# A change to a kernel

A Trainium2 kernel in raw Bass. Each change is traced through the code before it is run; then its result is given, and at the end why.

## The inputs

From the reference program:

~~~python
D_MODEL = 1024
BATCH = 1
SEQ = 256
DEPTH = 2
HEAD_DIM = 64
H_GDN = (3 * D_MODEL) // (8 * HEAD_DIM)
H_MOBA = D_MODEL // (4 * HEAD_DIM)
H_MLSTM = D_MODEL // HEAD_DIM - H_GDN - H_MOBA
W_GDN = H_GDN * HEAD_DIM
W_MOBA = H_MOBA * HEAD_DIM
W_MLSTM = H_MLSTM * HEAD_DIM
MIX_WIDTH = W_GDN + W_MOBA + W_MLSTM
CONV_WIDTH = 4
GDN_CHUNK = 64
MLSTM_CHUNK = 64
MOBA_BLOCK = 256
MOBA_TOPK = 3
MOBA_Q_BLOCK = 128
D_FF = 2816
N_SUB = 3
ALPHA = (2 * DEPTH) ** 0.25
BETA_INIT = (8 * DEPTH) ** -0.25
ADA_INIT = 0.1
LN_EPS = 1e-5
NORM_EPS = 1e-6
IN_SIZES = [3 * W_GDN, H_GDN, H_GDN, W_GDN,
            3 * W_MOBA,
            2 * W_MLSTM, W_MLSTM, H_MLSTM, H_MLSTM, W_MLSTM]
IN_SPLITS = [int(s) for s in np.cumsum(IN_SIZES)[:-1]]
D_IN = int(sum(IN_SIZES))
GRID_W = 64
CTX_LEN = 256
N_MIXERS = 4
Q_BLOCK = 128
ROPE_BASE = 10000.0
EPS = 1e-6
F32 = jnp.float32
MLA_HEADS = 16
MLA_Q_RANK = 384
MLA_KV_RANK = 256
MLA_NOPE = 64
MLA_ROPE = 32
MLA_V = 64
GLA_HEADS = 4
def setup_inputs(seed=0):
    out = dict(first_inputs(seed))
    for name, value in second_inputs(seed + 1).items():
        if name != "x":
            out[name + "_2"] = value
    return out
def setup_inputs(seed=0):
    import zlib
    import numpy as np
    out = dict(_drawn_inputs(seed))
    spreads = {}
    factors = {'ada_b': 3.015,
     'gdn_norm': 8.0,
     'mlstm_i_bias': 8.0,
     'mlstm_norm': 7.971,
     'ada_b_2': 2.808,
     'norm_g_2': 2.798,
     'mla_q_norm_2': 8.0,
     'mla_w_uq_2': 3.043,
     'mla_kv_norm_2': 8.0,
     'gla_b_gf_2': 7.374,
     'gla_b_gb_2': 8.0,
     'gla_o_norm_2': 5.885}
    for name, (base, spread) in spreads.items():
        noise = np.random.default_rng([zlib.crc32(name.encode()), seed]).standard_normal(out[name].shape)
        drawn = base * np.exp(spread * noise) if base else spread * noise
        out[name] = __import__('jax').numpy.asarray(drawn.astype(out[name].dtype))
    for name, factor in factors.items():
        out[name] = (out[name] * factor).astype(out[name].dtype)
    return out
~~~

## The kernel

This version passes the check below. Parts that the changes do not touch are left out, as marked.

~~~python
from contextlib import ExitStack
import numpy as np
import concourse.bass as bass
from concourse import mybir
ALU = mybir.AluOpType
ACT = mybir.ActivationFunctionType
AX = mybir.AxisListType
F32 = mybir.dt.float32
F32R = mybir.dt.float32r
P = 128
T = 256
D = 1024
# ... lines 13 to 38 left out
FFN_ORDER = [c for p in range(FT // 2 + 1) for c in
             ((("w13", 2 * p), ("w13", 2 * p + 1)) if p < FT // 2 else ()) + ((("w2", p - 1),) if p else ())]
# ... lines 41 to 55 left out
for _name, _n in [("ident", 128), ("ones", 256), ("blk", 128), ("pairs64", 6 * 64), ("halves", 448),
# ... lines 57 to 65 left out
    def named(self, *key):
        self.count += 1
        if key:
            assert key not in self.found, key
            self.found[key] = (self.semaphore.name, self.count)
def build(nc, stream, cond_in, cols_in, tab_in, wg_in, xt_in, ct_in, out, marks):
    found, order = {}, []
    with ExitStack() as ctx:
# ... lines 74 to 104 left out
        PS = ctx.enter_context(nc.psum_tensor("ps", [P, 8, 512], F32))
        tensor_done, scalar_done = sem("tensor_done"), sem("scalar_done")
        vector_done = sem("vector_done")
# ... lines 108 to 113 left out
        def step(*key):
            return marks[key][1] if marks else 1
        def step_of(*key):
            return (signals[marks[key][0]], marks[key][1]) if marks else (vector_done, 1)
# ... lines 118 to 125 left out
        def bank(b, lo=0, hi=512):
            return PS[:, b, lo:hi]
        def banks(b, n):
            return PS[:, :, :].rearrange("p b n -> p (b n)")[:, b * 512:b * 512 + n]
        def W(at, n):
            return wk[:, at:at + n]
# ... lines 132 to 137 left out
        def tiles(ap, n):
            return ap.rearrange("p (t n) -> p t n", n=n)
        def over(ap, k):
            return ap.unsqueeze(1).to_broadcast([ap.shape[0], k, ap.shape[1]])
        def each(ap, n):
            return ap.unsqueeze(2).to_broadcast([ap.shape[0], ap.shape[1], n])
        wg = tab[:, TAB["neg_t"][0]:TAB["neg_t"][0] + 1024]
        ident = table("ident")
        ones = table("ones", 0, 128)
        blk = table("blk")
        XS = slice(T, 2 * T)
        CS = slice(0, T)
        ff_ax, ff_res, ff_cen, ff_sq = [W(SCR + 2048 * i, 2048) for i in range(4)]
        ff_rstd = W(SCR + 8192, 256)
        ff_sil = [W(SCR + 8448 + 256 * i, 256) for i in range(2)]
        ff_h = W(SCR + 8960 + 8 * T, T)
        def whi(m, c):
            place = (c + (m == 3)) % HALVES
            return tiles(whi_wk[:, place, :], 256) if place < 3 else whi_xa[:, :, 0:T]
        def of_ffn(l, f, c):
            kind, i = FFN_ORDER[c]
            return found["chunk_no", kind, l, f, i][1]
        qkv = tiles(W(QKV, 3840), 256)
        mqk = tiles(W(MQK, 1024), 256)
        zg, og = res[:, 0:3, CS], res[:, 3:6, CS]
        vt = tiles(W(VT, 1280), 640)
# ... lines 164 to 170 stand in the diff
        g_x = g_dt[:, 0:768]
        g0 = SCR + 7680
        g_kb = tiles(W(g0, 768), 256)
        g_eg, g_kg, g_qd, g_kd = [tiles(W(g0 + 768 + 384 * i, 384), 128) for i in range(4)]
        g_ekd = g_kd
        g_vb = qkv[:, 6:9]
        g_vbt = tiles(W(g0 + 2304, 768), 384)
        g_kdt = W(g0 + 3072, 384)
        g_vn = tiles(W(QKV + 1536, 768), 384)
        g_r1, g_s = W(g0, 384), W(g0 + 384, 192)
        o_sq, o_rstd = W(SCR, 768), W(SCR + 768, 768)
        m_s, m_pt = tiles(W(NEW, 1536), 384), tiles(W(NEW + 1536, 1536), 384)
        l_w = tiles(W(SCR + 3072, 2304), 384)
        l_em, l_h = W(SCR + 5376, 768), W(NEW + 3072, 768)
        l_sq, l_rstd = W(NEW, 768), W(NEW + 768, 768)
        nm8, sm8 = small[:, 0:8], small[:, 8:16]
        glast = small[:, 16:19]
        rkeep = small[:, 20:21]
        rcoef = small[:, 22:24]
        rs_c = W(23040, 256)
        cond2 = W(13824, 2048)
        sq2, xn2 = W(0, 4096), W(4096, 4096)
# ... lines 193 to 244 left out
        def _(eng):
# ... lines 246 to 248 left out
            def mm(o, l, r, start, stop, free=False):
                last[0] = nc.tensor.matmul(o, l, r, start=start, stop=stop, skip_group_check=free)
# ... lines 251 to 277 left out
            def ffn(l, f):
# ... lines 279 to 286 left out
                for p in range(12):
                    if p < FT // 2:
                        for j in (2 * p, 2 * p + 1):
                            hi, lo = take_halves("w13", l, f, j)
# ... lines 291 to 293 left out
                            if j == 0:
                                for k in range(KT):
                                    eng.wait_ge(*step_of("xh", m, k))
# ... lines 297 to 377 left out
            def mixer(l):
# ... lines 379 to 402 left out
                def project_first(both):
                    hi, lo = both
                    for k in range(KT):
                        eng.wait_ge(*step_of("xh", m, k))
# ... lines 407 to 427 left out
                def part(name):
# ... lines 429 to 431 left out
                    if s >= 2:
                        eng.wait_ge(*step_of("fread", m, s - 2))
# ... lines 434 to 451 left out
                    elif kind == "ms":
                        h = int(what)
                        o = beside(s)
                        eng.wait_ge(*step_of("fread", m, 3))
# ... lines 456 to 463 left out
                    elif kind == "mo":
                        eng.wait_ge(*step_of("fread", m, 5))
# ... lines 466 to 487 left out
                        for n in range(2):
                            for st in range(2):
                                for h in pair:
                                    o = half(bank(0, 256 * n, 256 * n + 256), h)
                                    lhs = ones[:, 0:64] if n else vt[:, st, 256 + 64 * h:256 + 64 * h + 64]
                                    if st == 0:
                                        mm(o, lhs, l_w[:, h, 0:256], True, False, free=True)
                                    else:
                                        mm(o[:, P:T], lhs, l_w[:, h, 256:384], False, True, free=True)
                    last[0].then_inc(tensor_done, 1)
                    done.named("beside", m, s)
                def fill(n):
                    for name in BESIDE[at["n"]:at["n"] + n]:
                        part(name)
                    at["n"] += n
                for i, ch in enumerate(WIN_FIRST):
                    both = weight_halves(i, ch)
                    if i == 0:
                        project_first(both)
                    else:
                        for t in range(2):
# ... lines 509 to 526 stand in the diff
                for at_row, row, first in ((0, ROW_B, r_beta), (768, ROW_A, r_cs)):
                    for h in range(6):
                        mm(half(banks(4, 1536)[:, at_row + 256 * (h // 2):at_row + 256 * (h // 2) + 256], h),
                           each(ident[:, row + h:row + h + 1], 64)[:, 0, :], first, True, True, free=True)
                last[0].then_inc(tensor_done, 1)
                done.named("pairs", m)
                fill(1)
                eng.wait_ge(vector_done, step("colt", m))
                for h in range(6):
                    mm(banks(1, 1536)[:, 256 * h:256 * h + 256], each(ident[:, h:h + 1], 128)[:, 0, :], r_cs, True, True)
                last[0].then_inc(tensor_done, 1)
                done.named("gb", m)
                fill(1)
                eng.wait_ge(vector_done, step("kb", m))
                eng.wait_ge(vector_done, step("gb_read", m))
                K, Q = qkv[:, 3:6], qkv[:, 0:3]
                for h in [0, 2, 4, 1, 3, 5]:
                    if h == 1:
                        row_tile(1)
                    for c in range(2):
                        u = 2 * h + c
                        mm(banks(1, 1536)[:, P * u:P * u + P], head(K, h, c), head(g_kb, h, c), True, True)
# ... lines 549 to 551 left out
                for h in [0, 2, 4, 1, 3, 5]:
                    if h == 1:
                        row_tile(1)
                    for c in range(2):
                        u = 2 * h + c
                        mm(banks(4, 1536)[:, P * u:P * u + P], head(K, h, c), head(Q, h, c), True, True)
                last[0].then_inc(tensor_done, 1)
                done.named("qk", m)
                fill(2)
# ... lines 561 to 581 left out
                for li in range(1, 6):
                    for g in range(2):
                        eng.wait_ge(*step_of("t", m, li, g))
# ... lines 585 to 589 left out
                    fill(2)
# ... lines 591 to 602 left out
                    fill(2)
# ... lines 604 to 609 left out
                fill(2)
# ... lines 611 to 615 left out
                fill(2)
# ... lines 617 to 624 left out
                fill(2)
# ... lines 626 to 631 left out
                fill(2)
# ... lines 633 to 640 left out
                fill(2)
# ... lines 642 to 646 left out
                fill(1)
                eng.wait_ge(vector_done, step("vn1s", m))
                for h in range(6):
                    for c in range(2):
                        o = banks(4, 1024)[64 * (h % 2):64 * (h % 2) + 64, 256 * (h // 2) + P * c:256 * (h // 2) + P * c + P]
# ... lines 652 to 657 left out
                fill(2)
                eng.wait_ge(scalar_done, step("oa_sq", m))
                for t in range(3):
                    mm(banks(2, 1024)[:, 256 * t:256 * t + 256], blk, tiles(o_sq, 256)[:, t], True, True)
                last[0].then_inc(tensor_done, 1)
                done.named("oa_sum", m)
                fill(len(BESIDE) - 1 - at["n"])
# ... lines 665 to 675 left out
                fill(1)
# ... lines 677 to 679 left out
                for t in range(3):
                    mm(banks(6, 1024)[:, 256 * t:256 * t + 256], blk, tiles(l_h, 256)[:, t], True, True)
# ... lines 682 to 685 left out
                for t in range(3):
                    mm(banks(4, 1024)[:, 256 * t:256 * t + 256], blk, tiles(l_sq, 256)[:, t], True, True)
# ... lines 688 to 701 left out
            def mla():
# ... lines 703 to 745 left out
                def kv_read(g, i):
                    eng.wait_ge(*step_of("kv_read", g, i, 0))
                    if i < 2:
                        eng.wait_ge(*step_of("kv_read", g, i, 1))
                def queries(h):
# ... lines 751 to 754 left out
                    if h == 0:
                        eng.wait_ge(*step_of("in2_read", m, 8))
                    elif h == 1:
                        eng.wait_ge(*step_of("in2_read", m, 12))
# ... lines 759 to 782 left out
                def turned(h):
# ... lines 784 to 794 left out
                    for q in range(2):
                        for k in range(4):
                            at = 256 * k + P * q
                            turn(banks(6, 1024)[:, at:at + P], p_h[h % 2][:, 512 + 512 * q + P * k:512 + 512 * q + P * k + P])
# ... lines 799 to 819 left out
                for i in range(3):
# ... lines 821 to 827 left out
                    if i == 0:
                        for t in range(KT):
                            eng.wait_ge(*step_of("sqx", t // 4))
# ... lines 831 to 845 left out
                for i in range(3, 7):
# ... lines 847 to 852 left out
                    for n in (2 * i, 2 * i + 1):
                        if n == 12:
                            queries(0)
                        if n >= 6:
                            eng.wait_ge(*step_of("in2_read", m, n - 6))
# ... lines 858 to 875 left out
                for n in range(8, 14):
                    eng.wait_ge(*step_of("in2_read", m, n))
# ... lines 878 to 955 left out
            def gla():
# ... lines 957 to 967 left out
                def unit(cols_of, both, second):
                    u = at["u"]
                    b = where(u)
                    if freed(u) >= 0:
                        eng.wait_ge(*step_of("in2_read", m, freed(u)))
# ... lines 973 to 991 left out
                def gate_unit(both, t, second):
                    u, (hi, lo), at_t = at["u"], both, slice(P * t, P * t + P)
                    o = bank(where(u), 0, 256)
                    eng.wait_ge(*step_of("in2_read", m, freed(u)))
# ... lines 996 to 1015 left out
                def values(w, tp, second):
                    u = at["u"]
                    eng.wait_ge(*step_of("in2_read", m, freed(u)))
# ... lines 1019 to 1028 left out
                def gates(d):
                    eng.wait_ge(gates_in, 16)
                    eng.wait_ge(*step_of("in2_read", m, 0))
# ... lines 1032 to 1037 left out
                def pairs(li):
                    if li < 0:
                        eng.wait_ge(*step_of("in2_read", m, 8))
                        eng.wait_ge(*step_of("in2_read", m, 4))
# ... lines 1042 to 1061 left out
                def turned_keys(d):
                    eng.wait_ge(vector_done, step("kd", d))
                    eng.wait_ge(*step_of("in2_read", m, 4))
                    eng.wait_ge(*step_of("in2_read", m, 5))
# ... lines 1066 to 1093 left out
                for u in range(10, 18):
                    eng.wait_ge(*step_of("in2_read", m, u))
                for d in range(2):
                    for h in range(4):
                        o = banks(2 * d, 1024)[:, 256 * h:256 * h + 256]
# ... lines 1099 to 1111 left out
                for h in range(4):
                    for dvh in range(2):
                        lo = 256 * h + P * dvh
                        for t in range(2):
                            o = banks(0, 2048)[:, 2 * lo + P * t:2 * lo + P * t + P]
# ... lines 1117 to 1125 left out
                eng.wait_ge(*step_of("in2_read", m, 19))
                for h in range(4):
                    for dvh in range(2):
                        mm(banks(4, 1024)[:, 256 * h:256 * h + 256], ones, tiles(a_sq, 256)[:, 2 * h + dvh], dvh == 0, dvh == 1)
# ... lines 1130 to 1177 left out
        def _(eng):
            eng.dma_start(cond[:, :], cond_in[0:1, 0:D].partition_broadcast(P)).then_inc(cond_landed, 16)
            mid = found["chunk_no", "w13", 1, 1, 4][1]
            wg_after = found["chunk_no", "gla_in", 0][1]
            rows = 0
            for n, tag in enumerate(order):
                if tag == ("rounded",):
                    continue
                if n >= RING:
                    eng.wait_ge(*step_of("chunk", n - RING))
# ... lines 1188 to 1210 left out
        def _(eng):
# ... lines 1212 to 1226 left out
            def whole(m, c):
                n = of_ffn(m // 3, (m % 3) // 2, c)
                if c >= HALVES:
                    eng.wait_ge(*step_of("chunk", of_ffn(m // 3, (m % 3) // 2, c - HALVES)))
                elif m == 3:
                    eng.wait_ge(*step_of("chunk", of_ffn(0, 1, (29, 30, 31, 32)[c])))
                elif m:
                    eng.wait_ge(tensor_done, step("oa" if c < 3 else "acc", m - 1))
                eng.wait_ge(landed[n % RING], loads(n))
                act(whi(m, c), tiles(ring[:, n % RING, :], 256), ACT.Copy, "whole", m, c).then_inc(scalar_done, 1)
            def win_high(m, i):
                n = found["chunk_no", "win", m // 3, SPLIT_WIN[i]][1]
                eng.wait_ge(landed[n % RING], loads(n))
                eng.wait_ge(*step_of("chunk", n + 1 - RING))
                act(low[:, (n + 1) % RING, :], ring[:, n % RING, :], ACT.Copy, "wround", m, i).then_inc(scalar_done, 1)
# ... lines 1242 to 1254 left out
            def modulate():
                m, x = 0, aux[:, 0, :]
                whole(m, 0)
                eng.wait_ge(tokens_in, 16)
                eng.wait_ge(vector_done, step("aux", m))
                highs(m, res[:, :, XS], x[:, 0:8], mod[:, 0, 0:8], range(4))
                tokens(m, res[:, :, XS], x[:, 0:8], mod[:, 0, 0:8])
                whole(m, 1)
                whole(m, 2)
                whole(m, 3)
            def context(half):
                x = tiles(aux[:, 0, 0:32], 2)
                md = tiles(mod[:, 6 % 4, :], 2)
                eng.wait_ge(vector_done, step("aux", 6))
                for t in range(4 * half, 4 * half + 4):
                    eng.wait_ge(vector_done, step("xnc", half))
                    act(xa[:, t, CS], tiles(xn2, 512)[:, t, CS], ACT.Identity, "xc6", t, scale=x[:, t, 1:2], bias=md[:, t, 1:2]).then_inc(scalar_done, 1)
            def norm(m):
                to_ffn = m < 5 and m % 3
                if m == 5:
                    one_table()
                    eng.wait_ge(tensor_done, step("ms2c"))
                    log_mean(rs_c[:, :], bank(7, 256, 512), D, EPS)
                    root(rs_c[:, :], "rsc")
                if m % 3 != 1 and m < 5:
                    one_table()
                if to_ffn:
# ... lines 1282 to 1288 stand in the diff
                    act(ff_sq[:, 512 * q:512 * q + 512], ff_cen[:, 512 * q:512 * q + 512], ACT.Square, "sq", m, q).then_inc(scalar_done, 1)
                if m == 5:
                    context(0)
                eng.wait_ge(tensor_done, step("var", m))
                log_mean(ff_rstd, bank(5, 0, 256), D, LN_EPS, "ve", m)
                root(ff_rstd, "rstd", m)
                if m == 5:
                    context(1)
                    return
                co = aux[:, (m + 1) % 2, :]
                for t in range(4):
                    eng.wait_ge(vector_done, step("xn0", m, t) if t < 2 else step("xn", m, 1))
# ... lines 1301 to 1311 stand in the diff
                affine(m, res[:, :, XS], tiles(ff_cen, 256), cols[:, g0_:g0_ + 8], cols[:, b0_:b0_ + 8], range(4, 8), "normed", m)
            def ffn(l, f):
                m = 3 * l + 2 * f
                if m == 0:
                    modulate()
                eng.wait_ge(scalar_done, done.count)
                act(tiles(ff_ax, 256), res[:, :, XS], ACT.Copy, "ax", m, scale=ALPHA).then_inc(scalar_done, 1)
                for c, (kind, j) in enumerate(FFN_ORDER):
                    if kind == "w13":
                        eng.wait_ge(tensor_done, step("ab", m, j))
                        if j >= 2:
                            eng.wait_ge(vector_done, step("hf", m, j - 2))
# ... lines 1324 to 1329 stand in the diff
                        eng.wait_ge(tokens_in, 32)
                        act(tiles(ff_cen, 256), res[:, :, CS], ACT.Square, "sqc").then_inc(scalar_done, 1)
                norm(m)
            def mixer(l):
                m = 3 * l + 1
                at = {"n": 0}
                def gate_or_copy(t, src, *key):
                    if t < 12:
                        act(zg[:, t - 9], src, ACT.Silu, *key).then_inc(scalar_done, 1)
                    elif t < 16:
                        act(mqk[:, t - 12], src, ACT.Copy, *key).then_inc(scalar_done, 1)
                    else:
                        act(og[:, t - 22], src, ACT.Sigmoid, *key).then_inc(scalar_done, 1)
                def silu(t):
                    y = qkv[:, t if t < 9 else t - 7]
                    eng.wait_ge(vector_done, step("conv", m, t))
                    act(y, y, ACT.Silu, "silu", m, t).then_inc(scalar_done, 1)
                def part(s):
                    name = BESIDE[s]
                    kind = name.rstrip("0123456789.")
                    what = name[len(kind):]
                    key = ("fread", m, s)
# ... lines 1352 to 1381 left out
                        found["mo", m, p] = found[key]
                    elif kind == "lm":
                        p = int(what)
                        eng.wait_ge(tensor_done, step("beside", m, s))
                        act(l_em[:, 256 * p:256 * p + 256], beside(s, 256), ACT.Exp, *key).then_inc(scalar_done, 1)
                        found["em", m, p] = found[key]
                    elif kind == "lb":
                        h = int(what)
                        eng.wait_ge(*step_of("fread", m, s))
                        for st, u in ((0, slice(0, 256)), (1, slice(256, 384))):
                            act(l_w[:, h, u], l_w[:, h, u], ACT.Exp, *(("lexp", m, h) if st else ()),
                                bias=colt[:, st, ROW_I + h:ROW_I + h + 1]).then_inc(scalar_done, 1)
                def fill(n):
                    for s in range(at["n"], at["n"] + n):
                        part(s)
                    at["n"] += n
                eng.wait_ge(tensor_done, step("proj", m, 0))
                gate_or_copy(24, bank(1, 0, 256), "proj_read_a", m, 0)
                eng.wait_ge(vector_done, step("rab", m))
                act(r_ln, r_ab, ACT.Exp, scale=-1.0).then_inc(scalar_done, 1)
                eng.wait_ge(scalar_done, done.count)
                act(r_beta[32:64, :], r_u[32:64, :], ACT.Exp, "rbe", m).then_inc(scalar_done, 1)
# ... lines 1404 to 1410 stand in the diff
                        win_high(m, 5)
                    if t == 3:
                        win_high(m, 6)
                eng.wait_ge(scalar_done, done.count)
                act(g_sq, W(QKV, 1536), ACT.Square, "l2sq", m).then_inc(scalar_done, 1)
                one_table()
                eng.wait_ge(tensor_done, step("l2", m))
                log_mean(g_tt, banks(1, 1536), 1, EPS, "l2e", m)
                root(g_tt, "ri", m)
                win_high(m, 7)
                eng.wait_ge(tensor_done, step("proj", m, 5))
                gate_or_copy(9, bank(6, 256, 512), "proj_read_a", m, 5)
                silu(6)
                silu(7)
                silu(8)
                win_high(m, 8)
                fill(2)
                eng.wait_ge(tensor_done, step("pairs", m))
                eng.wait_ge(vector_done, step("kb", m))
                cs = tiles(banks(4, 1536)[:, 768:1536], 256)
                act(g_eg, cs[:, :, P:T], ACT.Exp, "eg", m).then_inc(scalar_done, 1)
                for t in range(3):
                    act(g_ekd[:, t, :], cs[:, t, 0:P], ACT.Exp, *(("ekd", m) if t == 2 else ()),
                        scale=-1.0, bias=glast[:, t:t + 1]).then_inc(scalar_done, 1)
                fill(1)
# ... lines 1436 to 1440 left out
                fill(3)
# ... lines 1442 to 1448 left out
                fill(20)
# ... lines 1450 to 1454 left out
                fill(11)
                eng.wait_ge(tensor_done, step("oa", m))
                act(o_sq, banks(4, 768), ACT.Square, "oa_sq", m).then_inc(scalar_done, 1)
                fill(4)
                one_table()
                eng.wait_ge(tensor_done, step("oa_sum", m))
                log_mean(o_rstd, banks(2, 768), HD, EPS)
                root(o_rstd, "oa_r", m)
                fill(len(BESIDE) - at["n"])
# ... lines 1464 to 1466 left out
                log_mean(l_rstd, banks(4, 768), HD, EPS)
# ... lines 1468 to 1471 left out
            def mla():
# ... lines 1473 to 1475 left out
                affine(5, res[:, :, XS], tiles(ff_cen, 256), cols[:, g0_:g0_ + 8], cols[:, b0_:b0_ + 8], range(0, 4), "normed", 5)
# ... lines 1477 to 1513 left out
                def pt_copy(h):
# ... lines 1515 to 1517 left out
                    act(pt_h[h % 2][:, 0:1024], banks(5, 1024), ACT.Copy, "pt_a", h).then_inc(scalar_done, 1)
# ... lines 1519 to 1536 left out
                def out_high(ch):
                    n = found["chunk_no", "wout2", 0, ch][1]
                    eng.wait_ge(landed[n % RING], loads(n))
                    eng.wait_ge(*step_of("chunk", n + 1 - RING))
# ... lines 1541 to 1558 left out
            def gla():
# ... lines 1560 to 1583 left out
                def high(*tag):
                    n = found[("chunk_no",) + tag][1]
                    eng.wait_ge(landed[n % RING], loads(n))
                    eng.wait_ge(*step_of("chunk", n + 1 - RING))
# ... lines 1588 to 1607 left out
                def turned(d):
                    eng.wait_ge(tensor_done, step("akdt", d))
                    act(a_kdt[d], banks(4, 1024), ACT.Copy, "akdts", d).then_inc(scalar_done, 1)
# ... lines 1611 to 1658 left out
                for d in range(2):
                    eng.wait_ge(tensor_done, step("ast", d))
                    eng.wait_ge(tensor_done, step("ast", 1))
                    act(a_st[:, 4 * d:4 * d + 4, :], tiles(banks(2 * d, 1024), 256), ACT.Copy, "ast_read", d).then_inc(scalar_done, 1)
# ... lines 1663 to 1672 left out
                act(a_sq, banks(0, 2048), ACT.Square, "aosq").then_inc(scalar_done, 1)
# ... lines 1674 to 1677 left out
                log_mean(a_rs, banks(4, 1024), 256, EPS)
# ... lines 1679 to 1710 left out
        def _(eng):
# ... lines 1712 to 1771 left out
            def win_low(m, i):
                n = found["chunk_no", "win", m // 3, SPLIT_WIN[i]][1]
                eng.wait_ge(scalar_done, step("wround", m, i))
                tt(low[:, n % RING, :], ring[:, n % RING, :], low[:, (n + 1) % RING, :].bitcast(F32), SUB, "wlow", m, i).then_inc(vector_done, 1)
            def lows(m, c, part=None):
                n = of_ffn(m // 3, (m % 3) // 2, c)
                eng.wait_ge(scalar_done, step("whole", m, c))
# ... lines 1779 to 1786 left out
                for t in range(KT):
                    eng.wait_ge(scalar_done, step("xh" if t < 4 else "xg", m, t))
                    tt(xlo[:, t, :], xa[:, t, XS], xhi[:, t, :].bitcast(F32), SUB, "xl", m, t).then_inc(vector_done, 1)
            def highs(m, i, scale, bias):
                eng.wait_ge(vector_done, done.count)
                for t in range(4, KT):
                    ts(xhi[:, t, :], i[:, t], scale[:, t:t + 1], MUL, bias[:, t:t + 1], ADD, "xh", m, t).then_inc(vector_done, 1)
            def modulate():
                m, x = 0, aux[:, 0, :]
                highs(m, res[:, :, XS], x[:, 0:8], mod[:, 0, 0:8])
                lows(m, 0)
                affine(xa[:, :, XS], res[:, :, XS], x[:, 0:8], mod[:, 0, 0:8], range(4))
                low_tokens(m)
                lows(m, 1)
                lows(m, 2)
            def context(half):
                hs = slice(4 * half, 4 * half + 4)
                eng.wait_ge(scalar_done, step("rsc"))
                tt(tiles(xn2, 512)[:, hs, CS], res[:, hs, CS], over(rs_c[:, :], 4), MUL, "xnc", half).then_inc(vector_done, 1)
            def norm(m):
                g = aux[:, m % 2, 8:16]
                to_ffn = m < 5 and m % 3
# ... lines 1809 to 1815 stand in the diff
                eng.wait_ge(tensor_done, step("accb", m, 0))
                eng.wait_ge(scalar_done, step("ax", m))
                eng.wait_ge(vector_done, done.count)
                for t in range(KT):
                    eng.wait_ge(tensor_done, step("accb", m, t // 2))
                    stt(tiles(ff_res, 256)[:, t], bank(t // 2, 256 * (t % 2), 256 * (t % 2) + 256), g[:, t:t + 1],
                        tiles(ff_ax, 256)[:, t], MUL, ADD, "res", m, t).then_inc(vector_done, 1)
                    if t == 3:
                        eng.wait_ge(vector_done, done.count)
                        tt(ff_sq[:, 0:512], ff_res[:, 0:512], ff_res[:, 512:1024], ADD).then_inc(vector_done, 1)
                    if t == 5:
                        eng.wait_ge(vector_done, done.count)
                        tt(ff_sq[:, 0:512], ff_sq[:, 0:512], ff_res[:, 1024:1536], ADD, "fold", m).then_inc(vector_done, 1)
                eng.wait_ge(tensor_done, step("mu", m))
                eng.wait_ge(vector_done, done.count)
                cen = tiles(ff_cen, 256)
                for q in range(4):
                    hs = slice(2 * q, 2 * q + 2)
                    stt(cen[:, hs], over(bank(4, 0, 256), 2), -1.0 / D, tiles(ff_res, 256)[:, hs], MUL, ADD, "cen", m, q).then_inc(vector_done, 1)
                for q in range(2, 4):
                    eng.wait_ge(scalar_done, step("sq", m, q))
                    tt(ff_sq[:, 512 * q:512 * q + 256], ff_sq[:, 512 * q:512 * q + 256], ff_sq[:, 512 * q + 256:512 * q + 512], ADD, "sqfold", m, q).then_inc(vector_done, 1)
# ... lines 1838 to 1848 left out
                if m == 5:
                    context(1)
                eng.wait_ge(scalar_done, step("rstd", m))
                for t in range(2):
                    tt(cen[:, t], cen[:, t], ff_rstd, MUL, "xn0", m, t).then_inc(vector_done, 1)
                found["xn", m, 0] = found["xn0", m, 1]
                for q in range(1, 4):
                    hs = slice(2 * q, 2 * q + 2)
                    tt(cen[:, hs], cen[:, hs], over(ff_rstd, 2), MUL, "xn", m, q).then_inc(vector_done, 1)
                if to_ffn:
                    highs(m + 1, cen, co[:, 16:24], co[:, 24:32])
                    affine(xa[:, :, XS], cen, co[:, 16:24], co[:, 24:32], range(4))
                    low_tokens(m + 1)
                    if m == 2:
                        lows(m + 1, 1, 1)
                    lows(m + 1, 2)
                elif m < 5:
                    highs(m + 1, cen, co[:, 16:24], co[:, 24:32])
                    affine(xa[:, :, XS], cen, co[:, 16:24], co[:, 24:32], range(4))
                    low_tokens(m + 1)
                    win_low(m + 1, 2)
                else:
# ... lines 1871 to 1877 stand in the diff
                    modulate()
                for c, (kind, j) in enumerate(FFN_ORDER):
                    if kind == "w13":
                        eng.wait_ge(scalar_done, step("sil", m, j))
                        eng.wait_ge(vector_done, done.count)
                        tt(ff_h, ff_sil[j % 2], bank(4 + j % 3, 256, 512), MUL, "hf", m, j).then_inc(vector_done, 1)
                        if j >= 4:
                            eng.wait_ge(tensor_done, step("down", m, j - 4))
                        eng.wait_ge(vector_done, done.count)
                        copy(hhi[:, j % 4, :], ff_h).then_inc(vector_done, 1)
                        eng.wait_ge(vector_done, done.count)
# ... lines 1889 to 1894 stand in the diff
                        eng.wait_ge(scalar_done, step("sqc"))
                        tt(ff_cen[:, 0:1024], ff_cen[:, 0:1024], ff_cen[:, 1024:2048], ADD).then_inc(vector_done, 1)
                        eng.wait_ge(vector_done, done.count)
                        tt(ff_cen[:, 0:512], ff_cen[:, 0:512], ff_cen[:, 512:1024], ADD, "sqcf").then_inc(vector_done, 1)
                    if kind == "w13" and j % 2:
                        for ch in ada_of(m, j // 2):
                            mod_part(m + 1, ch)
                        if j == 19:
                            modulation(m + 1)
                    elif kind == "w13" and late_ada(m, j // 2):
                        mod_part(m, late_ada(m, j // 2))
                norm(m)
            def mixer(l):
                m = 3 * l + 1
                at = {"n": 0}
                def conv(t, src, *key):
                    y = qkv[:, t if t < 9 else t - 7]
                    def cw(tap):
                        return col("gconv", 36 * l + 9 * tap + t) if t < 9 else col("mconv", 24 * l + 6 * tap + t - 16)
                    eng.wait_ge(vector_done, done.count)
                    ts(y, src, cw(3), MUL).then_inc(vector_done, 1)
                    for back in (1, 2):
# ... lines 1917 to 1973 left out
                def fill(n):
                    for s in range(at["n"], at["n"] + n):
                        part(s)
                        if BESIDE[s] in AFTER_MS:
                            normalise(AFTER_MS[BESIDE[s]])
                        if s in MOD_AT:
                            mod_half(m + 1, *MOD_AT[s])
                            if MOD_AT[s] == (GATE - 1, 1):
                                modulation(m + 1)
                    at["n"] += n
                def rows():
                    eng.wait_ge(scalar_done, step("rln", m))
                    eng.wait_ge(vector_done, done.count)
                    stt(r_ln, r_u, 0.0, r_ln, ALU.max, ADD).then_inc(vector_done, 1)
                    ts(rcoef[:, 1:2], rcoef[:, 0:1], -1.0, MUL).then_inc(vector_done, 1)
                    eng.wait_ge(vector_done, done.count)
                    ts(r_ln, r_ln, rcoef[:, 1:2], MUL).then_inc(vector_done, 1)
                    onesrow = table("ones")
                    eng.wait_ge(vector_done, done.count)
                    do(v.tensor_tensor_scan(r_cs[:, 0:P], onesrow[:, 0:P], r_ln[:, 0:P], 0.0, MUL, ADD)).then_inc(vector_done, 1)
                    eng.wait_ge(vector_done, done.count)
                    ts(rkeep, r_cs[:, P - 1:P], col("row_keep"), MUL).then_inc(vector_done, 1)
                    eng.wait_ge(vector_done, done.count)
                    do(v.tensor_tensor_scan(r_cs[:, P:T], onesrow[:, 0:P], r_ln[:, P:T], rkeep, MUL, ADD)).then_inc(vector_done, 1)
                    eng.wait_ge(vector_done, done.count)
                    ts(r_rw, r_cs, -1.0, MUL).then_inc(vector_done, 1)
                    I = slice(ROW_I, ROW_I + 32)
                    copy(r_nm, r_cs).then_inc(vector_done, 1)
                    eng.wait_ge(vector_done, done.count)
                    copy(r_nm[I, :], r_cs[ROW_F:ROW_F + 32, :]).then_inc(vector_done, 1)
                    eng.wait_ge(vector_done, done.count)
                    tt(r_rw[I, :], r_u[I, :], r_nm[I, :], SUB).then_inc(vector_done, 1)
                    eng.wait_ge(vector_done, done.count)
                    do(v.tensor_tensor_scan(r_max, r_rw, r_rw, 0.0, ALU.max, ALU.max)).then_inc(vector_done, 1)
                    eng.wait_ge(vector_done, done.count)
                    stt(r_nm, r_max, -1.0, r_nm, MUL, SUB).then_inc(vector_done, 1)
                    B = slice(ROW_B, ROW_B + 32)
                    ts(r_beta[B, :], r_beta[B, :], 1.0, ADD).then_inc(vector_done, 1)
                    eng.wait_ge(vector_done, done.count)
                    do(v.reciprocal(r_beta[B, :], r_beta[B, :]), "rows", m).then_inc(vector_done, 1)
                if l == 0:
# ... lines 2015 to 2022 stand in the diff
                        ts(r_beta, r_u, 0.0, MUL).then_inc(vector_done, 1)
                        stt(r_ab, r_u, -1.0, r_u, MUL, ALU.max, "rab", m).then_inc(vector_done, 1)
                        win_low(m, 3)
                        continue
                    for t in ((2 * ch, 2 * ch + 1) if ch < 4 else (8,)):
                        conv(t, bank(1 + i, 256 * (t % 2), 256 * (t % 2) + 256), *(("proj_read", m, i) if t % 2 or t == 8 else ()))
                    if ch < 2:
                        win_low(m, 4 + ch)
                    if ch == 2:
                        rows()
                        win_low(m, 6)
                win_low(m, 7)
                eng.wait_ge(scalar_done, step("ri", m))
                eng.wait_ge(vector_done, done.count)
                tt(W(QKV, 1536), W(QKV, 1536), g_tt, MUL).then_inc(vector_done, 1)
                eng.wait_ge(tensor_done, step("pairs", m))
                eng.wait_ge(vector_done, done.count)
                copy(W(COLT, 256), bank(1, 0, 256), "colt", m).then_inc(vector_done, 1)
                copy(glast, tiles(banks(4, 1536)[:, 768:1536], 256)[:, :, P - 1], "glast", m).then_inc(vector_done, 1)
                tt(g_kb, qkv[:, 3:6], tiles(banks(4, 768), 256), MUL).then_inc(vector_done, 1)
                eng.wait_ge(scalar_done, step("silu", m, 8))
# ... lines 2044 to 2049 stand in the diff
                tt(g_kg, g_kb[:, :, P:T], g_eg, MUL).then_inc(vector_done, 1)
                stt(g_qd, qkv[:, 0:3, P:T], QS, g_eg, MUL, MUL).then_inc(vector_done, 1)
                tt(g_kd, qkv[:, 3:6, 0:P], g_ekd, MUL, "gdn_in", m).then_inc(vector_done, 1)
                win_low(m, 8)
                eng.wait_ge(tensor_done, step("kk", m))
                eng.wait_ge(scalar_done, step("dt", m))
                eng.wait_ge(vector_done, done.count)
                kk, dt = tiles(banks(1, 1536), 128), tiles(g_dt, 128)
                for b in range(2):
                    hs = slice(64 * b, 64 * b + 64)
                    tt(tiles(g_ap, 64)[hs], kk[hs, :, hs], dt[hs, :, hs], MUL).then_inc(vector_done, 1)
                tt(tiles(g_a21, 64), kk[0:64, :, 64:P], dt[0:64, :, 64:P], MUL, "a21", m).then_inc(vector_done, 1)
                for g in range(2):
                    sl = slice(384 * g, 384 * g + 384)
                    eng.wait_ge(vector_done, done.count)
                    tt(tiles(g_tp[:, sl], 64), tiles(g_ap[:, sl], 64), over(table("halves", 0, 64), 6), MUL).then_inc(vector_done, 1)
                    eng.wait_ge(vector_done, done.count)
                    tt(tiles(g_tp[:, sl], 64), over(table("halves", 384, 64), 6), tiles(g_tp[:, sl], 64), SUB, "t0", m, g).then_inc(vector_done, 1)
                eng.wait_ge(tensor_done, step("qk", m))
                stt(g_att, banks(4, 1536), QS, g_dt, MUL, MUL, "att", m).then_inc(vector_done, 1)
                ts(tiles(g_tt, 128)[64:P, :, 0:64], tiles(g_ap, 64)[64:P], 0.0, MUL, None, None, "zero", m).then_inc(vector_done, 1)
                fill(3)
                for li in range(1, 6):
# ... lines 2073 to 2078 left out
                    fill(2)
# ... lines 2080 to 2087 left out
                    fill(2)
# ... lines 2089 to 2091 left out
                fill(2)
# ... lines 2093 to 2095 left out
                fill(2)
                eng.wait_ge(tensor_done, step("vn0", m))
                copy(g_vn[:, 0, :], bank(1, 0, 384), "vn0s", m).then_inc(vector_done, 1)
                fill(2)
                eng.wait_ge(tensor_done, step("s", m))
                copy(g_s, bank(2, 0, 192), "ss", m).then_inc(vector_done, 1)
                fill(2)
                eng.wait_ge(tensor_done, step("ks", m))
                tt(g_r1, g_vbt[:, 1, :], bank(3, 0, 384), SUB, "r1", m).then_inc(vector_done, 1)
                fill(2)
                eng.wait_ge(tensor_done, step("vn1", m))
                copy(g_vn[:, 1, :], bank(1, 0, 384), "vn1s", m).then_inc(vector_done, 1)
                fill(3)
                fill(4)
                eng.wait_ge(scalar_done, step("oa_r", m))
                tt(o_rstd, banks(4, 768), o_rstd, MUL).then_inc(vector_done, 1)
                eng.wait_ge(vector_done, done.count)
                stt(xa[:, 0:3, CS], tiles(o_rstd, 256), col("gdn_norm", l), zg, MUL, MUL, "oa_done", m).then_inc(vector_done, 1)
                fill(len(BESIDE) - at["n"])
                eng.wait_ge(tensor_done, step("lmu", m))
                eng.wait_ge(vector_done, done.count)
                stt(l_h, banks(6, 768), -1.0 / HD, l_h, MUL, ADD, "lcen", m).then_inc(vector_done, 1)
# ... lines 2118 to 2122 left out
            def mla():
# ... lines 2124 to 2156 left out
                def maxima(h):
# ... lines 2158 to 2162 left out
                    do(v.tensor_reduce(nm[:, 2:4], tiles(banks(3, 1024), 512), AX.X, ALU.max, negate=True)).then_inc(vector_done, 1)
# ... lines 2164 to 2218 left out
            def gla():
# ... lines 2220 to 2324 left out
                for h in range(6):
                    if h < 4:
                        tt(o4[:, h], tiles(banks(0, 2048)[:, 512 * h:512 * h + 512], 256), over(tiles(a_rs, 256)[:, h], 2), MUL, "aon", h).then_inc(vector_done, 1)
                    if 0 < h < 5:
                        eng.wait_ge(vector_done, step("aon", h - 1))
                        for dvh in range(2):
                            k = 2 * h - 2 + dvh
                            eng.wait_ge(*(step_of("in2_read", m, 17 + k) if k else step_of("gate0")))
# ... lines 2333 to 2361 left out
def constant_tables():
# ... lines 2363 to 2369 left out
    put("blk", (i[:, None] // 64 == i[None, :] // 64))
    first = np.stack([(i[:, None] // (2 * s) == i[None, :] // (2 * s)) & (i[:, None] // s % 2 == 0) & (i[None, :] // s % 2 == 1)
                      for s in LEVELS], 1)
    both = [first[:, li] + first[:, li].T for li in range(6)]
# ... lines 2374 to 2427 left out
def chunk_of(tag, a):
    kind = tag[0]
    if kind == "ada":
        m, ch = tag[1:]
# ... lines 2432 to 2434 left out
    if kind == "w13":
# ... lines 2436 to 2441 left out
        l, ch = tag[1:]
# ... lines 2443 to 2505 left out
~~~

## The check

Each version is built for the chip and then run in the instruction-level simulator with its race detector on. The run must end, and the outputs must be finite and agree with the reference within bounds. A version can fail by a data race, a semaphore race, a deadlock, NaN or inf, wrong values, a read of memory that it has not written, or a refusal by the build. The simulator fills memory that was never written with NaN and refuses most reads of bytes that still belong to an earlier tile.

## Change 1, to the kernel above

~~~diff
--- before.py
+++ after.py
@@ -164,7 +164,7 @@
         r_cs, r_rw, r_max, r_nm, r_beta = [W(ROWS + 256 * i, 256) for i in range(5)]
         colt = tiles(W(COLT, 256), 128)
         g_t, g_tt, g_dt, g_at, g_att = [W(SCR + 1536 * i, 1536) for i in range(5)]
-        r_u, r_ab, r_ln = [g_at[:, 256 * i:256 * i + 256] for i in range(3)]
+        r_u, r_ab, r_ln = W(23040, 256), W(23296, 256), r_rw
         g_sq = g_t
         g_t, g_tp = g_t[:, 0:768], g_t[:, 768:1536]
         g_ap, g_a21 = g_at[:, 0:768], g_at[0:64, 768:1536]
@@ -509,18 +509,20 @@
                             project_halves(bank(1 + i, 256 * t, 256 * t + 256), both, ch, t)
                     release()
                     found["proj", m, i] = found["chunk", held[0]]
-                    if i == 4:
-                        for p in range(3):
-                            eng.wait_ge(*step_of("proj_read", m, p))
-                        eng.wait_ge(scalar_done, step("l2sq", m))
-                        for t in range(6):
-                            mm(banks(1, 1536)[:, 256 * t:256 * t + 256], blk, tiles(g_sq, 256)[:, t], True, True)
-                        last[0].then_inc(tensor_done, 1)
-                        done.named("l2", m)
-                fill(2)
+                fill(1)
+                for p in range(3):
+                    eng.wait_ge(*step_of("proj_read", m, p))
+                eng.wait_ge(scalar_done, step("proj_read_a", m, 0))
+                eng.wait_ge(scalar_done, step("l2sq", m))
+                for t in range(6):
+                    mm(banks(1, 1536)[:, 256 * t:256 * t + 256], blk, tiles(g_sq, 256)[:, t], True, True)
+                last[0].then_inc(tensor_done, 1)
+                done.named("l2", m)
+                fill(1)
                 eng.wait_ge(vector_done, step("rows", m))
                 for p in range(3, 6):
                     eng.wait_ge(*step_of("proj_read", m, p))
+                eng.wait_ge(scalar_done, step("proj_read_a", m, 5))
                 eng.wait_ge(scalar_done, step("l2e", m))
                 for t in range(2):
                     turn(bank(1, P * t, P * t + P), r_rw[:, P * t:P * t + P])
@@ -1282,7 +1284,6 @@
                     whole(m + 1, 0)
                     whole(m + 1, 1)
                 elif m < 5:
-                    win_high(m + 1, 0)
                     win_high(m + 1, 1)
                 for q in range(4):
                     eng.wait_ge(vector_done, step("cen", m, q))
@@ -1301,11 +1302,13 @@
                     highs(m + 1, tiles(ff_cen, 256), co[:, 16:24], co[:, 24:32], range(t, t + 1))
                 eng.wait_ge(vector_done, step("xn", m, 3))
                 tokens(m + 1, tiles(ff_cen, 256), co[:, 16:24], co[:, 24:32])
+                if not to_ffn:
+                    win_high(m + 1, 2)
+                    return
                 for c in range(2, 4):
-                    if to_ffn:
-                        whole(m + 1, c)
-                    else:
-                        win_high(m + 1, c)
+                    whole(m + 1, c)
+                normed(m)
+            def normed(m):
                 g0_, b0_ = COLS["ln_g"][0] + 8 * m, COLS["ln_b"][0] + 8 * m
                 affine(m, res[:, :, XS], tiles(ff_cen, 256), cols[:, g0_:g0_ + 8], cols[:, b0_:b0_ + 8], range(0, 4))
                 eng.wait_ge(vector_done, step("xn", m, 3))
@@ -1324,6 +1327,8 @@
                         act(ff_sil[j % 2], bank(4 + j % 3, 0, 256), ACT.Silu, "sil", m, j).then_inc(scalar_done, 1)
                     if c + HALVES < len(FFN_ORDER):
                         whole(m, c + HALVES)
+                    if kind == "w13" and j == 20 and f == 0:
+                        win_high(m + 1, 0)
                     if m == 5 and kind == "w13" and j == 2:
                         conditions(0)
                     if m == 5 and kind == "w13" and j == 15:
@@ -1404,7 +1409,9 @@
                 act(rcoef[:, 0:1], col("row_log", l), ACT.Exp, "rco", m).then_inc(scalar_done, 1)
                 eng.wait_ge(scalar_done, done.count)
                 act(r_ln, r_ln, ACT.Ln, "rln", m, bias=1.0).then_inc(scalar_done, 1)
+                win_high(m, 3)
                 win_high(m, 4)
+                normed(m - 1)
                 for t in range(6):
                     silu(t)
                     if t == 1:
@@ -1809,7 +1816,6 @@
                 if to_ffn:
                     lows(m + 1, 0)
                 elif m < 5:
-                    win_low(m + 1, 0)
                     win_low(m + 1, 1)
                 if m % 3 == 1:
                     lows(m + 1, 1)
@@ -1871,7 +1877,8 @@
                     affine(res[:, :, XS], cen, col("ln_g", 40, 8), col("ln_b", 40, 8), range(4, 8))
                     eng.wait_ge(vector_done, done.count)
                     tt(sq_x[:, 4:8], res[:, 4:8, XS], res[:, 4:8, XS], MUL, "sqx", 1).then_inc(vector_done, 1)
-                eng.wait_ge(scalar_done, step("normed", m))
+                if m % 3:
+                    eng.wait_ge(scalar_done, step("normed", m))
             def ffn(l, f):
                 m = 3 * l + 2 * f
                 if m == 0:
@@ -1889,6 +1896,8 @@
                         tt(hlo[:, j % 4, :], ff_h, hhi[:, j % 4, :].bitcast(F32), SUB, "h", m, j).then_inc(vector_done, 1)
                     if c + 3 < len(FFN_ORDER):
                         lows(m, c + 3)
+                    if kind == "w13" and j == 20 and f == 0:
+                        win_low(m + 1, 0)
                     if kind == "w13" and j == 20 and m in SPLIT_MODS:
                         gate(m)
                     if m == 5 and kind == "w13" and j == 18:
@@ -2015,8 +2024,6 @@
                     eng.wait_ge(tables_in, 16)
                 for i, ch in enumerate(WIN_FIRST):
                     eng.wait_ge(tensor_done, step("proj", m, i))
-                    if ch in (12, 4):
-                        eng.wait_ge(scalar_done, step("proj_read_a", m, i))
                     if ch == 12:
                         ts(r_u, bank(1, 256, 512), col("row_bias", l), ADD, col("row_sign"), MUL, "proj_read", m, i).then_inc(vector_done, 1)
                         eng.wait_ge(vector_done, done.count)
@@ -2044,6 +2051,7 @@
                 tt(g_vb, qkv[:, 6:9], tiles(banks(4, 768), 256), MUL, "kb", m).then_inc(vector_done, 1)
                 fill(3)
                 eng.wait_ge(tensor_done, step("gb", m))
+                eng.wait_ge(scalar_done, step("normed", m - 1))
                 eng.wait_ge(vector_done, done.count)
                 tt(tiles(g_dt, 128), tiles(banks(1, 1536), 128), over(table("neg_t", 0, 128), 12), ADD, "gb_read", m).then_inc(vector_done, 1)
                 eng.wait_ge(scalar_done, step("ekd", m))
~~~

### Trace

1. The diff, hunk by hunk.
   - Aliases: `r_u` and `r_ab` move from `g_at` to W(23040) and W(23296), and `r_ln` becomes `r_rw`.
   - TensorE: the `l2` block (banks 1 to 3) leaves the `i == 4` trip and goes after the loop, between two `fill(1)` calls. Waits on `proj_read_a` 0 and 5 are added.
   - ScalarE `norm`: `win_high(m + 1, 0)` is removed, `win_high(.., 3)` leaves, and the closing affine becomes `normed(m)`, which is skipped when `to_ffn` is false.
   - ScalarE `ffn`: `win_high(m + 1, 0)` is added at j == 20.
   - ScalarE `mixer`: `win_high(m, 3)` and `normed(m - 1)` are added.
   - VectorE `norm`: `win_low(.., 0)` is removed, and the `normed` wait stays only for `m % 3`.
   - VectorE `ffn`: `win_low(m + 1, 0)` is added at j == 20.
   - VectorE `mixer`: the wait on `proj_read_a` for ch 12 and 4 is removed, and a wait on `normed` is added before `gb_read`.

2. Why do `r_u` and `r_ab` move? `ff_cen` is SCR+4096..6144 and `g_at` is SCR+4608..6144. `normed(m - 1)` now reads `ff_cen` inside the mixer, so the old place would have been overwritten under it. The new place shares 23040..23296 with `rs_c`, which ScalarE writes only for m == 5, after mixers 1 and 4. The upper end is 23552. The size of `wk` and other users of that range are left out.

3. Does `r_ln = r_rw` destroy a live value? ScalarE writes Exp and then Ln there, with `eng.wait_ge(scalar_done, done.count)` between. VectorE waits `rln`, forms the decays in place, and scans into `r_cs`. The last reader of `r_ln` is the second scan. `ts(r_rw, r_cs, -1.0, MUL)` follows a wait on `done.count`, so the overwrite comes after that read. TensorE reads `r_rw` only after `rows`.

4. Can the late `normed` read an overwritten `ff_cen`? VectorE writes before the new wait include `glast`, `g_kb` (SCR+7680 and up) and `g_vb` in QKV. `g_t` and `g_tt` end at SCR+3072. `g_x` is SCR+3072..3840. The first overlapping write is `g_dt` (SCR+3072..4608), and the line before it is `eng.wait_ge(scalar_done, step("normed", m - 1))`. `g_ap` and `g_a21` come later on VectorE. The parts of `fill(3)` stand before that wait, and BESIDE is left out. `l_w` overlaps `g_dt`, which must live until `att`, so the early parts can hardly write `l_w`.

5. Is the skipped wait in VectorE `norm` covered? For m = 0 and 3, `m % 3` is 0 and the mixer's wait takes over. For m = 1, 2, 4 and 5 the wait remains. `normed` writes `res[:, :, XS]`, while `zg` and `og` use the CS columns, so those do not overlap.

6. Is there a deadlock through `l2`? TensorE runs six projections, then part 0, and only then `l2`.
   - `l2` waits `proj_read` 0..2, `proj_read_a` 0 and `l2sq`. ScalarE gives `l2sq` after silu(0..5), with `win_high` 5 and 6 on the way.
   - ScalarE runs `win_high(m, 7)` only after `ri`, which needs `l2`. If part 1 uses split 7, it now stands after `l2`, so no cycle closes there.
   - VectorE's `win_low(m, 7)` stands after the loop and waits on ScalarE.
   - `proj_read_a` 5 is issued after `l2` and `win_high` 7, and TensorE asks for it after both fills.

7. Is `win_high(m + 1, 0)` at j == 20 too early? After w13 20 the order holds w13 21, w2 9 and w2 10, then later chunks. The call waits `landed` and chunk n + 1 - RING. RING and the exact stream order are left out. The printed waits guard both slots. `win_low` waits `wround`, which ScalarE issues in the same trip. `win_high(m, 3)` follows `rln`, and VectorE's `win_low(m, 3)` follows `rab`, which `rln` depends on. The order is consistent.

8. What did the removed wait order? At i = 0, ch = 12, both halves of the projection lie in bank 1.
   - ScalarE: `eng.wait_ge(tensor_done, step("proj", m, 0))`, then `gate_or_copy(24, bank(1, 0, 256), "proj_read_a", m, 0)`.
   - VectorE, now: `eng.wait_ge(tensor_done, step("proj", m, i))`, then `ts(r_u, bank(1, 256, 512), ...)`.

   Both wait for the same increment of `tensor_done` and nothing else. The columns are disjoint, but the 2 KiB bank and all four quadrants are the same. The Trainium skill's PSUM page states that ScalarE and VectorE reads of one bank and quadrant at once raise `PSUM_COLLISION`, even at disjoint columns, and that readers mostly get wrong data.

9. Does another line order these two? VectorE's preceding instructions in `norm(0)` no longer wait for `normed`, and that wait concerned earlier ScalarE work anyway. ScalarE waits on `rab` only after its bank read. TensorE's added `eng.wait_ge(scalar_done, step("proj_read_a", m, 0))` orders its own later writes to banks 1 to 3 against ScalarE, not VectorE against ScalarE. The reads stay unordered, and one semaphore step releases them together.

10. The second place is i = 5, ch = 4. VectorE's `conv` of t = 8 reads bank 6, columns 0..256, after `proj` 5. ScalarE's `gate_or_copy(9, bank(6, 256, 512), ...)` also waits only `proj` 5, after `ri`. `ri` depends on `l2`, and `l2` waits `proj_read` 0..2, not 5. This pair is unordered too, though further apart in time. The added TensorE wait again protects only later writes to the bank.

11. Weighing. The aliases, the late `normed` and the moved `l2` close on printed waits, apart from left-out constants. The removed wait was the only order between two engines reading one bank, at bank 1 in the first mixer and again at bank 6. The first is met on every schedule, since one increment releases both reads. What remains open is whether the check counts two reads of one bank as a conflict; the hardware does. The forecast is a PSUM bank conflict between ScalarE and VectorE on bank 1 at m = 1.

Verdict before the run: it fails with a data race (chance of passing: 27 in 100).

### Result

The version failed with a data race.

~~~text
PsumBankConflict: PSUM bank conflict (core 0): Activation READ(ps) and the earlier DVE READ(ps) both use PSUM bank 1, partitions 0-31, and nothing orders them: the earlier instruction is DVE instruction #259 and engine Activation is only synchronized with DVE instructions through #257.
Prior Instruction I-14744 : DVE TensorScalarPtr wait:S[tensor_done]>=39 out=[dt.float32@wk_set+23040:[[23552, 128], [1, 256]]] in=[dt.float32@ps_set+768:[[4096, 128], [1, 256]], dt.float32@cols_set+408:[[463, 128], [1, 1]], dt.float32@cols_set+410:[[463, 128], [1, 1]]] op0=AluOpType.add reverse0=False op1=AluOpType.mult reverse1=False apply_transpose=False is_tensor_scalar_addr=False is_scalar_tensor_tensor=False is_tensor_tensor_scan=False negate_second_output=False  update:S[vector_done]++1
Current Instruction I-12686 : ACT Activation wait:S[tensor_done]>=39 out=[dt.float32@res_set+2560:[[4096, 128], [1, 256]]] in=[dt.float32@ps_set+512:[[4096, 128], [1, 256]], 0, 1, 0] func=ActivationFunctionType.Sigmoid  update:S[scalar_done]++1
~~~

## Trying a fix

Steps 8 and 9 found it: DVE I-14744 and Activation I-12686, both behind `tensor_done` 39, read bank 1, and Activation knows DVE only through #257, not #259. The removed `proj_read_a` wait must return, at ch 12 and at step 10's ch 4, since TensorE's waits cannot order these reads.

~~~diff
--- before.py
+++ after.py
@@ -2025,4 +2025,6 @@
                 for i, ch in enumerate(WIN_FIRST):
                     eng.wait_ge(tensor_done, step("proj", m, i))
+                    if ch in (12, 4):
+                        eng.wait_ge(scalar_done, step("proj_read_a", m, i))
                     if ch == 12:
                         ts(r_u, bank(1, 256, 512), col("row_bias", l), ADD, col("row_sign"), MUL, "proj_read", m, i).then_inc(vector_done, 1)
~~~

VectorE now reads banks 1 and 6 only after ScalarE's read of each. No cycle shows: ScalarE's first read precedes its wait on `rab`, and its second needs `l2`, which asks only for `proj_read` 0 to 2 and `l2sq`, all before `conv` of t = 8. Left open are faults hidden so far: users of 23040 to 23552, early parts writing over `ff_cen`, and the ring order of the moved splits. These rest on left-out lines. Chance of passing: 77 in 100.

The patched version passed the check.

The run confirms that with the restored wait the check passes; the patched version was not run on a chip. The patch cures the fault, and gives up VectorE reading its half of bank 1 or 6 before ScalarE has read the other. TensorE's two `proj_read_a` waits stay, now implied by `proj_read`. No run tested the `ch` 4 wait alone. The forecast's "asks only" is false: `l2` also waits `step("proj_read_a", m, 0)`, which is given earlier.

## Why change 1 failed

The deciding rule: accesses of two engines to one PSUM bank and quadrant must be ordered, reads and disjoint columns included. The message says that nothing orders these two, and the Trainium skill's PSUM page states that two engines may not access one bank and quadrant at once. Before the change, `if ch in (12, 4):` in VectorE's loop guarded both places. That page measured the error and wrong data on trn2, so overlapping reads would harm a chip too.

The trace in hindsight. The forecast was right. Step 8 decided it, with the same pair and bank as the message; step 9 holds in finding no other order. One detail of step 4 is off: the `normed` wait is not the line directly before the `g_dt` write, since `eng.wait_ge(vector_done, done.count)` stands between them, which does not weaken the order. Step 9's "releases them together" and step 11's "met on every schedule" are too strong: the increment permits both reads, but either engine may still be at earlier work, so the missing order is certain and an overlap in time is not.

The result settles step 11's doubt: the check does count two reads of one bank as a conflict. The pair on bank 6 in step 10 follows from the same removal and was not reported; the patched version's wait covers ch 4 as well.

Steps 2, 4, 6 and 7 leaned partly on left-out lines (the size of `wk`, BESIDE, RING). The patched version keeps those edits and passed in the simulator, which settles nothing about a chip.

To carry over. When a wait between ScalarE and VectorE is removed or moved to TensorE, check whether the two engines access the same PSUM bank and quadrant with nothing else ordering them, as after one `tensor_done` increment: a wait on a third engine orders them only if the later of the two also waits for what that engine does after it, and disjoint columns do not help.
